# A change to a kernel

A Trainium2 kernel in Tile. Each change is traced through the code before it is run; then its result is given, and at the end why.

## The inputs

From the reference program:

~~~python
D_MODEL = 1024
BATCH = 1
SEQ = 512
DEPTH = 1
N_META = 16
SSM_WIDTH = D_MODEL // 2
SSM_GROUP = 16
SSM_GROUPS = SSM_WIDTH // SSM_GROUP
SSM_STATE = 64
MLSTM_WIDTH = D_MODEL // 2
MLSTM_HEADS = 4
MLSTM_HEAD_DIM = MLSTM_WIDTH // MLSTM_HEADS
MLSTM_CHUNK = 64
QK_CONV = 4
FFN_DIM = 2816
FFN_CONV = 3
NORM_EPS = 1e-6
PAD_LOG_INPUT_GATE = -1e4
IN_WIDTHS = (SSM_WIDTH, MLSTM_WIDTH, MLSTM_WIDTH, MLSTM_WIDTH, MLSTM_WIDTH, MLSTM_HEADS, MLSTM_HEADS, D_MODEL, D_MODEL)
IN_SPLITS = tuple(int(s) for s in np.cumsum(IN_WIDTHS)[:-1])
N_IN = int(sum(IN_WIDTHS))
HEAD_DIM = 64
N_HEADS = D_MODEL // HEAD_DIM
N_MOBA = N_HEADS // 4
N_FOX = (N_HEADS - N_MOBA) // 2
N_DIL = N_HEADS - N_MOBA - N_FOX
N_ALIBI = N_MOBA + N_DIL
MOBA_BLOCK = 256
MOBA_TOPK = 3
MOBA_QCHUNK = 32
FOX_QBLOCK = 128
DIL_PAIRS = ((128, 1), (512, 4), (2048, 16))
DIL_BLOCK = 128
D_FF = 4 * D_MODEL
QKV_COLS = 3 * D_MODEL
FOX_GATE_COLS = N_FOX * HEAD_DIM
W_MOBA = N_MOBA * HEAD_DIM
EPS = 1e-6
def setup_inputs(seed=0):
    out = dict(first_inputs(seed))
    for name, value in second_inputs(seed + 1).items():
        if name != "x":
            out[name + "_2"] = value
    return out
def setup_inputs(seed=0):
    import zlib
    import numpy as np
    out = dict(_drawn_inputs(seed))
    spreads = {}
    factors = {'g_mix_post': 3.292,
     'ssm_lambda_re': 8.0,
     'b_qk_conv': 4.444,
     'g_head_norm': 3.896,
     'g_ffn_pre': 3.214,
     'g_ffn_post': 4.757,
     'b_ffn_conv': 4.746,
     'attn_norm_2': 5.109,
     'b_forget_2': 3.489,
     'q_gain_2': 8.0,
     'k_gain_2': 8.0,
     'out_gain_2': 6.346,
     'mlp_norm_2': 4.356}
    for name, (base, spread) in spreads.items():
        noise = np.random.default_rng([zlib.crc32(name.encode()), seed]).standard_normal(out[name].shape)
        drawn = base * np.exp(spread * noise) if base else spread * noise
        out[name] = __import__('jax').numpy.asarray(drawn.astype(out[name].dtype))
    for name, factor in factors.items():
        out[name] = (out[name] * factor).astype(out[name].dtype)
    return out
~~~

## The kernel

This version passes the check below. Parts that the changes do not touch are left out, as marked.

~~~python
import math
from contextlib import ExitStack
import numpy as np
import concourse.bass as bass
import concourse.tile as tile
from concourse import mybir
from concourse._compat import with_exitstack
F = mybir.dt.float32
R = mybir.dt.float32r
I32 = mybir.dt.int32
AF = mybir.ActivationFunctionType
OP = mybir.AluOpType
PSUM = bass.MemoryType.PSUM
D = 1024
L = 528
S = 512
HF = 258
EPS = 1e-6
NEG = -1e30
G, NP, GH, NCH = 32, 64, 16, 66
VEC = {}
_n = 0
# ... lines 23 to 30 left out
NVEC = _n
def layout(i):
# ... lines 33 to 37 left out
    def cols(a):
        a = a.reshape(-1)
        return a.reshape(-1, 128).T
    vec = np.zeros((128, NVEC), f4)
    def put(name, a):
        b, e = VEC[name]
        vec[: a.shape[0], b : b + a.shape[1]] = a
# ... lines 45 to 64 left out
    cr, ci = (i[k][0].transpose(2, 0, 1) for k in ("ssm_c_re", "ssm_c_im"))
    o["ssm"] = np.stack([np.concatenate(p, axis=0).reshape(128, G * GH)
                         for p in ((br, bi), (bi, br), (cr, ci), (ci, cr))], axis=1)
    def tiles(w):
        k, m = w.shape
        return w.reshape(k // 128, 128, m // 128, 128).transpose(2, 1, 0, 3).reshape(m // 128, 128, k)
# ... lines 71 to 88 left out
    def tok(w):
        return w.reshape(8, 128, 256).transpose(1, 0, 2).reshape(128, 2048)
# ... lines 91 to 107 left out
OUT_SHAPE = (8, 128, S)
class Core:
    def __init__(self, tc, ctx, I, O, dbg=False):
        self.dbg = dbg
        self.wpx, self.wi = None, 0
        self.tc, self.nc, self.I, self.O, self.ctx = tc, tc.nc, I, O, ctx
        nc = tc.nc
        self.cp = ctx.enter_context(tc.tile_pool(name="const", bufs=1))
        self.wp = ctx.enter_context(tc.tile_pool(name="weights", bufs=2))
        self.xp = ctx.enter_context(tc.tile_pool(name="xn", bufs=1))
        self.sp = ctx.enter_context(tc.tile_pool(name="small", bufs=2))
        self.sp.tile([128, 8], F, name="pad", bufs=1)
        self.ones = self.cp.tile([128, 1], F, name="ones")
        nc.vector.memset(self.ones, 1.0)
        self.vec = self.cp.tile([128, NVEC], F, name="vec")
        nc.scalar.dma_start(self.vec, I["vec"])
        warm = self.cp.tile([128, 1], F, name="warm")
        nc.scalar.activation(warm, self.ones, AF.Square)
        self.idn = self.cp.tile([128, 128], F, name="idn")
# ... lines 127 to 129 left out
        self.xh = self.xp.tile([128, 8, L], R, name="xh")
        self.xl = self.xp.tile([128, 8, L], R, name="xl")
        self.x2h, self.x2l = (x.rearrange("p k n -> p (k n)")[:, : 8 * S].rearrange("p (k n) -> p k n", n=S)
                              for x in (self.xh, self.xl))
    def v(self, name, c=0, n=1, p=128):
        b = VEC[name][0]
        return self.vec[:p, b + c : b + c + n]
    def split_w(self, src, n, eng=None, parts=None):
        nc = self.nc
        self.wi += 1
        wp = self.wpx if self.wpx is not None and self.wi % 2 else self.wp
        raw = self.wp.tile([128, 1024], F, name="wr", tag="wr", bufs=3)
        dst = raw[:, :n]
        nc.sync.dma_start(dst if len(src.shape) == 2 else dst.rearrange("p (m k) -> p m k", m=src.shape[1]), src)
        hi, lo = parts or (wp.tile([128, 1024], R, name=nm, tag=nm, bufs=2) for nm in ("wh", "wl"))
        nc.scalar.copy(hi[:, :n], raw[:, :n])
        (eng or nc.vector).tensor_sub(lo[:, :n], raw[:, :n], hi[:, :n].bitcast(F))
        return hi.rearrange("p (k m) -> p k m", m=128), lo.rearrange("p (k m) -> p k m", m=128)
    def mm3(self, outs, w, kt, xh, xl, first=True, last=True, order=None):
        hi, lo = w
        order = order or range(kt)
        for k in order:
            for t, (a, x) in enumerate(((hi, xh), (hi, xl), (lo, xh))):
                for p, o in enumerate(outs):
                    self.mm = self.nc.tensor.matmul(o, a[:, k, :], x(k, p), start=first and k == order[0] and t == 0,
                                                    stop=last and k == order[-1] and t == 2)
    def rsqrt(self, v, n):
        nc, sp = self.nc, self.sp
        i = sp.tile([128, n], I32, name="rs_i", tag=f"rs_i{n}")
# ... lines 159 to 161 left out
        h = sp.tile([128, 2, n], F, name="rs_h", tag=f"rs_h{n}")
        a = sp.tile([128, n], F, name="rs_a", tag=f"rs_a{n}")
        for it, (p, q) in enumerate(((0.703952253, 2.38924456 * 0.703952253), (0.5 * 1.000000317, 1.5 * 1.000000317))):
# ... lines 165 to 167 left out
            y2 = sp.tile([128, n], F, name="rs_y", tag=f"rs_y{n}")
# ... lines 169 to 171 left out
    def tok_rstd(self, ps, acc, starts, scale=1.0 / D, spin=None):
        nc, n = self.nc, len(starts)
        for i, a in enumerate(acc):
            last = self.tok_sum(ps, a, starts, i == 0, i == len(acc) - 1)
            if spin is not None and spin[i]:
                self.spin(*spin[i], last)
        return self.tok_finish(ps, n, scale)
    def tok_sum(self, ps, a, starts, first, last):
        for j, s in enumerate(starts):
            ins = self.nc.tensor.matmul(ps[:, j : j + 1], a[:, s : s + 128], self.ones, start=first and j == 0,
                                        stop=last, skip_group_check=True)
        return ins
    def tok_finish(self, ps, n, scale=1.0 / D):
        nc = self.nc
        v = self.sp.tile([128, n], F, name="ms", tag=f"ms{n}")
        nc.vector.tensor_scalar(v, ps[:, :n], scale, EPS, op0=OP.mult, op1=OP.add)
        return self.rsqrt(v, n)
    def bcast_cols(self, cols, placed):
        for j, o in placed:
            ins = self.nc.tensor.transpose(o, cols[:, j : j + 1].to_broadcast([128, 128]), self.idn)
        return ins
    def spin(self, ps, n, after=None):
        with self.tc.issue_after(after.ins) if after is not None else ExitStack():
            for _ in range(n):
                self.nc.tensor.matmul(ps[:, :128], self.idn, self.idn, start=True, stop=True, skip_group_check=True)
    def exp_small(self, x, n):
        nc, sp = self.nc, self.sp
        def t(nm, d=F):
            return sp.tile([128, n], d, name=nm, tag=f"{nm}{n}", bufs=1)
# ... lines 201 to 217 left out
HEADTOK = (14, 270)
def mixer(c):
    nc, tc, I = c.nc, c.tc, c.I
    V, A, P = nc.vector, nc.scalar, nc.gpsimd
    xh, xl = c.xh, c.xl
    with ExitStack() as ctx:
        mp = ctx.enter_context(tc.tile_pool(name="mix", bufs=1))
        c.m4 = mp.tile([128, 128], F, name="m4")
        c.mB = mp.tile([16, 128], F, name="mB")
# ... lines 227 to 229 left out
        pd, pm = c.pd, c.pm
        def dense_ps():
            return pd.tile([128, 2, 512], F, name="d", tag="d")
        def misc():
            return pm.tile([128, 512], F, name="m", tag="m")
        hp = ctx.enter_context(tc.tile_pool(name="heads", bufs=1))
        dr = ctx.enter_context(tc.tile_pool(name="restack", bufs=2, space=bass.MemoryType.DRAM))
        fctx = ctx.enter_context(ExitStack())
        fs = fctx.enter_context(tc.tile_pool(name="front", bufs=1))
        ssm = Ssm(c, hp, fs, misc, dr)
        with tc.tile_pool(name="xin", bufs=7, side="right") as xi:
            xts = []
            wgh = Mlstm.gate_weights(c, hp)
            for k in range(8):
                xt = xi.tile([128, L], F, name="xt")
                nc.sync.dma_start(xt, I["hT"][k])
                if k == 7:
                    w0 = c.split_w(I["w1"][0], 1024)
# ... lines 248 to 252 left out
            for k in range(8):
                sq = xi.tile([128, L], F, name="sq", tag="sq" if k % 2 else f"acc{k}", bufs=2 if k % 2 else 1)
# ... lines 255 to 260 left out
        rstd = mp.tile([128, L], F, name="rstd")
        rst2 = mp.tile([128, 2, HF], F, name="rst2")
# ... lines 263 to 270 left out
        def proj_full(idx, w=None):
            w = w or c.split_w(I["w1"][idx], 1024)
            ps = dense_ps()
            c.mm3([ps[:, 0, :264], ps[:, 1, :264]], w, 8,
                  lambda k, p: xh[:, k, 264 * p : 264 * p + 264], lambda k, p: xl[:, k, 264 * p : 264 * p + 264])
            return ps
        def proj_part(src, n=1024, a=None, b=None):
            w = c.split_w(src, n)
            ps = dense_ps()
            if a is None:
                fa = lambda k, p: xh[:, k, HEADTOK[p] : HEADTOK[p] + HF]
                fb = lambda k, p: xl[:, k, HEADTOK[p] : HEADTOK[p] + HF]
            else:
                fa, fb = (lambda k, p: a[:, k, p]), (lambda k, p: b[:, k, p])
            c.mm3([ps[:, 0, :HF], ps[:, 1, :HF]], w, n // 128, fa, fb)
            return ps
        fs2 = fctx.enter_context(tc.tile_pool(name="front2", bufs=1))
        ssm.fs2 = fs2
        ml = Mlstm(c, hp, misc, rstd, proj_full, proj_part, rst2)
        ml.wgh = wgh
        ml.gates()
        ssm.load()
        coeffs, first, root = ssm.coeffs(), ml.proj(0), c.root
        for m in range(4):
            with tc.high_priority():
                w = c.split_w(I["w1"][m], 1024) if m else w0
            ps = proj_full(m, w)
            u = fs2.tile([128, 8, NCH], F, name="u", tag="sa", bufs=2)
            for p in range(2):
                V.tensor_tensor(u[:, ::-1, 33 * p : 33 * p + 33].rearrange("p j c -> p c j"),
                                ps[:, p, :264].rearrange("p (c j) -> p c j", j=8),
                                rstd[:, 264 * p : 264 * p + 264].rearrange("p (c j) -> p c j", j=8), op=OP.mult)
            ssm.load_u(m, u)
            with tc.issue_after(root.ins) if m else ExitStack():
                if m < 2:
                    next(coeffs, None)
        ssm.pads()
        for m in range(4):
            next(first, None)
            ssm.prep(m)
            if m:
                ssm.inputs(m - 1)
        ssm.inputs(3)
        ssm.recur()
        ssm.powers()
        first = ml.proj(1)
        ml.rows(fs2)
        for m in range(4):
            next(first, None)
            with tc.issue_after(ml.last.ins):
                ssm.ctable(m)
            with tc.issue_after(c.mm.ins):
                ssm.intra(m)
        for _ in first:
            pass
        fctx.close()
        bctx = ctx.enter_context(ExitStack())
        bp = bctx.enter_context(tc.tile_pool(name="yb", bufs=1))
        ybh = bp.tile([128, 4, 2, HF], R, name="ybh")
        ybl = bp.tile([128, 4, 2, HF], R, name="ybl")
        cctx = ctx.enter_context(ExitStack())
        ml.cp = cctx.enter_context(tc.tile_pool(name="core", bufs=1))
        ml.consts()
        gp = cctx.enter_context(tc.tile_pool(name="gates", bufs=1))
        yctx = ctx.enter_context(ExitStack())
        yp = yctx.enter_context(tc.tile_pool(name="ya", bufs=1, side="right"))
        ya = hp.tile([128, 2, 4, 2, HF], R, name="ya", tag="A17")
        yah, yal = ya[:, 0], ya[:, 1]
        mgh = hp.tile([128, 8, 2, HF], R, name="mgh", tag="B18")
        mgl = [None] * 8
        def glu():
            yas = yield from ssm.back(yp)
            for m in range(4):
                for p in range(2):
                    t = yas[:, m, HEADTOK[p] : HEADTOK[p] + HF]
                    A.copy(yah[:, m, p], t)
                    V.tensor_sub(yal[:, m, p], t, yah[:, m, p].bitcast(F))
            yield
            for m in range(4):
                ps = proj_part(I["wglu"][m], 512, yah, yal)
                sg = yp.tile([128, 2, HF], F, name="sg", tag="sg", bufs=2)
                A.activation(sg, ps[:, :, :HF], AF.Sigmoid)
# ... lines 353 to 356 left out
            for m in range(4):
                for p in range(2):
                    t = yas[:, m, HEADTOK[p] : HEADTOK[p] + HF]
                    A.copy(yah[:, m, p], t)
                    V.tensor_sub(yal[:, m, p], t, yah[:, m, p].bitcast(F))
        def merge(m):
            sig = []
            for j in range(2):
                ps = proj_part(I["w1"][20 + 2 * m + j])
                own = m == 0 or m == 1 and j == 0
                sg = (gp if own else hp).tile([128, 2, HF], F, name=f"sg{j}", tag=f"sig{m}{j}" if own else "sig",
                                              bufs=1 if own else 7)
                V.tensor_mul(sg, ps[:, :, :HF], rst2)
                A.activation(sg, sg, AF.Sigmoid)
                sig.append(sg)
            yield
            for j, (a, b) in enumerate(((yah, yal), (ybh, ybl))):
                ps = proj_part(I["wab"][m, j], 512, a, b)
                V.tensor_mul(sig[j], ps[:, :, :HF], sig[j])
            P.tensor_add(sig[0], sig[0], sig[1])
            A.copy(mgh[:, m], sig[0])
            mgl[m] = hp.tile([128, 2, HF], R, name="mgl", tag="qkv", bufs=11)
            V.tensor_sub(mgl[m], sig[0], mgh[:, m].bitcast(F))
        side = glu()
        weave([ml.core(0, ybh, ybl), ml.proj(2)])
        weave([ml.core(1, ybh, ybl), ml.proj(3)])
        pipe = [merge(m) for m in range(8)]
        weave([ml.core(2, ybh, ybl)], side, pipe[:2], limit=3, skip=1)
        weave([ml.core(3, ybh, ybl)], side, pipe[2:4])
        for _ in side:
            pass
        for m in range(9):
            if 3 < m < 8:
                next(pipe[m])
            if m:
                for _ in pipe[m - 1]:
                    pass
# ... lines 394 to 396 left out
        rp = c.ctx.enter_context(tc.tile_pool(name="resid", bufs=1, side="right"))
        c.x1 = y = rp.tile([128, 8, 2, HF], F, name="x1")
        rp.tile([128, 72], F, name="rpad")
        c.wpx = c.fctx.enter_context(tc.tile_pool(name="fweights", bufs=2, side="right"))
        op = ctx.enter_context(tc.tile_pool(name="merge", bufs=2))
# ... lines 402 to 411 left out
        for m in range(8):
            xr = op.tile([128, 2, HF], F, name="xr", tag="xr", bufs=4)
            for p in range(2):
                nc.sync.dma_start(xr[:, p], I["hT"][m][:, HEADTOK[p] : HEADTOK[p] + HF])
            t = op.tile([128, 2, HF], F, name="pt", tag="pt", bufs=2)
            for p, ps in enumerate((pa, pb)):
                V.scalar_tensor_tensor(t[:, p], y[:, m, p], c.v("g_mix_post", m), ps[:, 2 * p : 2 * p + HF],
                                       op0=OP.mult, op1=OP.mult)
# ... lines 420 to 428 left out
        with tc.high_priority():
            ffn_rstd = pre.finish(misc(), (0, 128, 256, 384, 388))
            rr = c.xp.tile([128, 2, HF], F, name="ffn_rstd", tag="rrow")
# ... lines 432 to 437 left out
    return rr
def weave(gens, side=None, once=(), limit=99, skip=0):
    live, once = list(gens), list(once)
    while live or once:
        for g in list(live):
            if next(g, live) is live:
                live.remove(g)
        skip -= 1
        if side is not None and limit > 0 and skip < 0:
            next(side, None)
            limit -= 1
        if once:
            next(once.pop(0))
class SumSq:
    def __init__(self, c, pool, n, count, eng=None, direct=1):
        self.c, self.pool, self.n, self.count, self.k, self.direct = c, pool, n, count, 0, direct
        self.eng = eng or c.nc.gpsimd
        self.parts = []
    def add(self, y, a=1):
        c = self.c
        if self.k == 0:
            sq = self.pool.tile([128, self.n], F, name="nacc", tag="nacc", bufs=1)
        elif self.direct > 1 and self.k >= self.count - self.direct:
            sq = self.pool.tile([128, self.n], F, name="ndir", tag="tab", bufs=3)
        else:
            sq = self.pool.tile([128, self.n], F, name="nsq", tag="nsq", bufs=2)
# ... lines 464 to 470 left out
    def __init__(self, c, pool, n, count=8, eng=None, direct=1):
        super().__init__(c, pool, n, count, eng, direct)
# ... lines 473 to 488 left out
    def __init__(self, c, pool, n, g, direct=1):
        super().__init__(c, pool, n, 8, direct=direct)
        self.g = g
    def part(self, k, x, a=slice(0, 2)):
        c, nc = self.c, self.c.nc
        if self.n == S:
            h, l = (t[:, k].rearrange("p (a b) -> p a b", a=2)[:, a] for t in (c.x2h, c.x2l))
        else:
            h, l = (t[:, k].rearrange("p (a b) -> p a b", a=2)[:, a, :HF] for t in (c.xh, c.xl))
        nc.scalar.activation(h, x[:, a], AF.Copy, scale=c.v(self.g, k))
        nc.vector.scalar_tensor_tensor(l, x[:, a], c.v(self.g, k), h.bitcast(F), op0=OP.mult, op1=OP.subtract)
    def split(self, k, x):
        self.part(k, x)
        self.add(x, 2)
    def finish(self, ps, starts):
        return self.c.tok_rstd(ps, self.parts, starts)
class Ssm:
    def __init__(self, c, pool, front, misc, dram):
        self.c, self.ss, self.misc, self.dr = c, front, misc, dram
        self.hp = pool
        ss = front
        self.rb = ss.tile([128, 2, G, GH], F, name="ssm_b", tag="t4", bufs=2)
        self.rc = ss.tile([128, 2, G, GH], F, name="ssm_c")
        self.CA = pool.tile([128, G, 9, GH], F, name="CA", tag="B18")
        self.X = pool.tile([128, 2, G, NCH], F, name="X", tag="A17")
        self.Yi = pool.tile([128, G, NCH], F, name="Yi")
        self.AR = pool.tile([128, 2, 2, G], F, name="AR")
        self.U, self.ws, self.tm = {}, {}, {}
    def pads(self):
        ss, dram = self.ss, self.dr
        z = ss.tile([GH, 8, 112], F, name="z", tag="t4", bufs=2)
        self.c.nc.vector.memset(z, 0.0)
        self.kd = []
        for i in range(4):
            kd = dram.tile([GH, 8, 240], F, name="kd", tag=f"kd{i}", bufs=1)
            self.c.nc.scalar.dma_start(kd[:, :, :112], z)
            self.kd.append(kd)
    def load(self):
        nc, I = self.c.nc, self.c.I
        nc.sync.dma_start(self.rb.rearrange("p a g h -> p a (g h)"), I["ssm"][:, 0:2])
        nc.sync.dma_start(self.rc.rearrange("p a g h -> p a (g h)"), I["ssm"][:, 2:4])
    def t32(self, nm, n=G, dt=F):
        return self.ss.tile([128, n], dt, name=nm, tag=f"sm{n}", bufs=13)
    def coeffs(self):
        c, nc, ss = self.c, self.c.nc, self.ss
        V, A = nc.vector, nc.scalar
# ... lines 535 to 558 left out
        pr = ss.tile([128, 9, G], F, name="pr")
        pi = ss.tile([128, 9, G], F, name="pi")
# ... lines 561 to 564 left out
        for lo, n in ((1, 1), (2, 2), (4, 4)):
# ... lines 566 to 569 left out
            m1 = ss.tile([128, 4, G], F, name="m1", tag="cm", bufs=2)
# ... lines 571 to 573 left out
            m2 = ss.tile([128, 4, G], F, name="m2", tag="cm", bufs=2)
# ... lines 575 to 595 left out
        self.BB1 = ss.tile([128, G, GH], F, name="BB1")
        self.BB2 = ss.tile([128, G, GH], F, name="BB2")
        m3 = ss.tile([128, G, GH], F, name="m3", tag="m34")
        def bc(x):
            return x.unsqueeze(2).to_broadcast([128, G, GH])
        rc = self.rc[:, 0].rearrange("p g h -> p (g h)")
        V.tensor_scalar_mul(rc, rc, sg)
# ... lines 603 to 605 left out
        m4 = ss.tile([128, G, GH], F, name="m4", tag="m34")
# ... lines 607 to 611 left out
        self.pis = ss.tile([128, 9, G], F, name="pis")
# ... lines 613 to 617 left out
    def powers(self):
        V = self.c.nc.vector
        self.pin = self.fs2.tile([128, 9, G], F, name="cpow", tag="ws", bufs=2)
        V.tensor_scalar_mul(self.pin.rearrange("p e g -> p (e g)"), self.pi.rearrange("p e g -> p (e g)"), -1.0)
    def table(self, eng, out, tmp, x1, x2, p1, p2, gs, e0, ne):
        n = 8
        shp = [128, n, ne, GH]
        def xb(x):
            return x[:, gs : gs + n].unsqueeze(2).to_broadcast(shp)
        def pb(p):
            return p[:, e0 : e0 + ne, gs : gs + n].rearrange("p e g -> p g e").unsqueeze(3).to_broadcast(shp)
        eng.tensor_tensor(tmp, xb(x2), pb(p2), op=OP.mult)
        eng.tensor_tensor(out, xb(x1), pb(p1), op=OP.mult)
        eng.tensor_tensor(out, out, tmp, op=OP.add)
    def load_u(self, m, u):
        nc = self.c.nc
        U = self.U[m] = self.hp.tile([128, 8, NCH], F, name="U", tag="qkv", bufs=11)
        ud = self.dr.tile([8, 128, NCH], F, name="ud", tag="ud")
        nc.scalar.dma_start(ud.rearrange("r p c -> p r c"), u)
        nc.scalar.dma_start(U.rearrange("p g c -> p (g c)"), ud.rearrange("r (h g) c -> (r h) (g c)", g=8))
    def prep(self, m):
        c, nc, ss, misc = self.c, self.c.nc, self.ss, self.misc
        V, A = nc.vector, nc.scalar
        gs = 8 * m
        wt = ss.tile([128, 8, 8, GH], F, name="wt", tag="t4", bufs=2)
        tmp = ss.tile([128, 8, 8, GH], F, name="tmp", tag="tt", bufs=1)
        self.table(V, wt, tmp, self.BB1, self.BB2, self.pr, self.pis, gs, 0, 8)
        self.kernel(m, wt)
        ws = self.fs2.tile([128, 8, 128], F, name="ws", tag="ws", bufs=2)
        for q in range(2):
            ps = misc()
            for j in range(4):
                nc.tensor.transpose(ps[:, 128 * j : 128 * j + 128],
                                    wt[:, 4 * q + j].rearrange("p e h -> p (e h)"), c.idn)
            A.copy(ws[:, 4 * q : 4 * q + 4].rearrange("p g m -> p (g m)"), ps)
        self.ws[m] = ws
    def inputs(self, m):
        c, nc, misc = self.c, self.c.nc, self.misc
        A = nc.scalar
        gs, U, ws = 8 * m, self.U[m], self.ws[m]
# ... lines 658 to 666 left out
    def ctable(self, m):
        tmp = self.ss.tile([128, 8, 9, GH], F, name="tmp", tag="t4", bufs=2)
        self.table(self.c.nc.vector, self.CA[:, 8 * m : 8 * m + 8], tmp, self.rc[:, 0], self.rc[:, 1], self.pr, self.pin,
                   8 * m, 0, 9)
    def kernel(self, m, wt):
        c, nc, misc = self.c, self.c.nc, self.misc
        V, A = nc.vector, nc.scalar
        gs = 8 * m
        kt = self.fs2.tile([128, 8, GH], F, name="kt", tag="kt", bufs=2)
        ps = misc()
        for j in range(8):
            nc.tensor.matmul(ps[:, GH * j : GH * j + GH], wt[:, j].rearrange("p e h -> p (e h)"),
                             self.rc[:, 0, gs + j], start=True, stop=True)
        A.copy(kt.rearrange("p g h -> p (g h)"), ps[:, : 8 * GH])
        dm = self.fs2.tile([GH, 8, GH], F, name="dm")
        V.tensor_mul(dm, c.idn[:GH, :GH].unsqueeze(1).to_broadcast([GH, 8, GH]),
                     c.v("d_t", gs, 8, GH).unsqueeze(2).to_broadcast([GH, 8, GH]))
        V.tensor_add(kt[:GH], kt[:GH], dm)
        kd = self.kd[m]
        nc.sync.dma_start(bass.AP(tensor=kd.tensor, offset=kd.offset + 112,
                                  ap=[[GH, 8], [1920, GH], [240, 8], [1, GH]]), kt)
        tm = self.tm[m] = self.fs2.tile([128, 8, 128], F, name="tm", tag="tm", bufs=4)
        nc.scalar.dma_start(tm, bass.AP(tensor=kd.tensor, offset=kd.offset,
                                        ap=[[16, 8], [1920, GH], [240, 8], [1, 128]]))
    def intra(self, m):
        nc, misc, A = self.c.nc, self.misc, self.c.nc.scalar
        gs, U, tm = 8 * m, self.U[m], self.tm.pop(m)
        for q in range(2):
            ps = misc()
            for j in range(4):
                nc.tensor.matmul(ps[:, NCH * j : NCH * j + NCH], tm[:, 4 * q + j], U[:, 4 * q + j],
                                 start=True, stop=True)
            A.copy(self.Yi[:, gs + 4 * q : gs + 4 * q + 4].rearrange("p g c -> p (g c)"), ps[:, : 4 * NCH])
    def recur(self):
        P, X = self.c.nc.gpsimd, self.X
        for k in range(1, NCH - 1):
            a = self.hp.tile([128, 2, 2, G], F, name="ra", tag="ra", bufs=2)
            b = self.hp.tile([128, 2, G], F, name="rb", tag="rb", bufs=2)
            P.tensor_tensor(a, self.AR, X[:, :, :, k - 1].unsqueeze(1).to_broadcast([128, 2, 2, G]), op=OP.mult)
            P.tensor_tensor(b, a[:, 0], a[:, 1, ::-1], op=OP.add)
            P.tensor_tensor(X[:, :, :, k], X[:, :, :, k], b, op=OP.add)
    def back(self, yp):
        c, nc, misc = self.c, self.c.nc, self.misc
        V, A = nc.vector, nc.scalar
        yas = yp.tile([128, 4, L], F, name="yas")
        for m in range(4):
            gs = 8 * m
            ys = yp.tile([128, 8, NCH], F, name="ys", tag="ys")
# ... lines 715 to 723 left out
            yt = yp.tile([128, 8, NCH], F, name="yt", tag="yt")
            yd = self.dr.tile([8, 128, NCH], F, name="yd", tag="ud")
# ... lines 726 to 731 left out
class Mlstm:
    TS = (0, 128, 256, 384, 400)
    SS = (0, 128, 256, 384, 512)
    PO = (0, 528, 928, 1200, 1344)
    def __init__(self, c, pool, misc, rstd, proj_full, proj_part, rst2):
        self.c, self.hd, self.misc, self.rstd, self.rst2 = c, pool, misc, rstd, rst2
        self.proj_full, self.proj_part = proj_full, proj_part
        self.ready = {}
    @staticmethod
    def gate_weights(c, hd):
        nc = c.nc
        V, A = nc.vector, nc.scalar
        raw = hd.tile([128, 8, 8], F, name="wgr")
        nc.scalar.dma_start(raw.rearrange("p k m -> p (k m)"), c.I["wg"])
        hi = c.wp.tile([128, 8, 128], R, name="wgh", tag="wh", bufs=2)
        V.memset(hi.bitcast(F), 0.0)
        for d, s in ((0, 4), (32, 0)):
            A.copy(hi[:, :, d : d + 4], raw[:, :, s : s + 4])
            V.tensor_sub(hi[:, :, 64 + d : 68 + d], raw[:, :, s : s + 4], hi[:, :, d : d + 4].bitcast(F))
        return hi
    def gates(self):
        c, nc, hd, misc = self.c, self.c.nc, self.hd, self.misc
        V, A, P = nc.vector, nc.scalar, nc.gpsimd
# ... lines 755 to 761 left out
        self.f = f = hd.tile([4, L], F, name="f", tag="qkv", bufs=11)
        self.li = li = hd.tile([4, L], F, name="li", tag="qkv", bufs=11)
# ... lines 764 to 769 left out
    def rows(self, fs2):
        c, nc, hd, misc = self.c, self.c.nc, self.hd, self.misc
        V, A, P = nc.vector, nc.scalar, nc.gpsimd
        def row(nm):
            return hd.tile([4, L], F, name=nm, tag="h2", bufs=3)
        f, li = (fs2.tile([4, L], F, name=nm, tag="sa", bufs=2) for nm in ("f2", "li2"))
        V.tensor_mul(f, self.f, self.rstd[0:4])
        V.tensor_mul(li, self.li, self.rstd[0:4])
        V.tensor_scalar_add(f, f, c.v("bg_f", 0, 1, 4))
        V.tensor_scalar_add(li, li, c.v("bg_i", 0, 1, 4))
        lf = c_log_sigmoid(c, row, f, L)
        B = hd.tile([4, L], F, name="B", tag="qkv", bufs=11)
        V.tensor_tensor_scan(B, lf, lf, 0.0, op0=OP.add, op1=OP.bypass)
        V.tensor_sub(li, li, B)
        cm = hd.tile([4, L], F, name="cm")
        V.tensor_tensor_scan(cm, li, li, 0.0, op0=OP.max, op1=OP.max)
        V.tensor_add(B, B, cm)
        V.tensor_scalar_mul(cm, cm, -1.0)
        self.nM = cm
        ps = misc()
        for i in range(5):
            s = self.SS[i]
            n = min(128, L - s)
            nc.tensor.transpose(ps[:n, 4 * i : 4 * i + 4], li[:, s : s + n], c.idn[:4, :4])
            t = self.TS[i]
            nc.tensor.transpose(ps[:, 32 + 4 * i : 36 + 4 * i], B[:, t : t + 128], c.idn[:4, :4])
        self.Ac = hd.tile([128, 5, 4], F, name="Ac")
        acf = self.Ac.rearrange("p i h -> p (i h)")
        A.copy(acf[:, :16], ps[:, :16])
        A.copy(acf[:16, 16:20], ps[:16, 16:20])
        self.em = hd.tile([128, 5, 4], F, name="em")
        A.activation(self.em.rearrange("p i h -> p (i h)"), ps[:, 32:52], AF.Exp, scale=-1.0)
    def consts(self):
        c, nc, cp = self.c, self.c.nc, self.cp
        self.Vt = cp.tile([128, 5, 132], F, name="Vt")
        nc.vector.memset(self.Vt[:, :, 128:129], 1.0)
        self.m4, self.mB = c.m4, c.mB
    def conv(self, ps, ch, out):
        c, nc, hd = self.c, self.c.nc, self.hd
        V, A, P = nc.vector, nc.scalar, nc.gpsimd
        cv = hd.tile([128, 3 + L], F, name="cv", tag="h2", bufs=3)
        V.memset(cv[:, :3], 0.0)
        self.last = V.tensor_mul(cv[:, 3:].rearrange("p (a b) -> p a b", a=2), ps[:, :, :264],
                                 self.rstd.rearrange("p (a b) -> p a b", a=2))
        y = hd.tile([128, L], F, name="cy", tag="h2", bufs=3)
        A.activation(y, cv[:, 3:], AF.Identity, scale=c.v("w_qk", 4 * ch + 3), bias=c.v("b_qk", ch))
        for i in (2, 1, 0):
            V.scalar_tensor_tensor(y, cv[:, i : i + L], c.v("w_qk", 4 * ch + i), y, op0=OP.mult, op1=OP.add)
        A.activation(out, y, AF.Silu)
    def proj(self, h):
        c, nc, hd = self.c, self.c.nc, self.hd
        V, A = nc.vector, nc.scalar
        q = hd.tile([128, L], F, name="q", tag="qkv", bufs=11)
        self.conv(self.proj_full(4 + 4 * h), h, q)
        yield
        k = hd.tile([128, L], F, name="k", tag="qkv", bufs=11)
        self.conv(self.proj_full(5 + 4 * h), 4 + h, k)
        yield
        ps = self.proj_full(6 + 4 * h)
        v = hd.tile([128, L], F, name="v", tag="qkv", bufs=11)
        self.last = V.tensor_mul(v.rearrange("p (a b) -> p a b", a=2), ps[:, :, :264],
                                 self.rstd.rearrange("p (a b) -> p a b", a=2))
        yield
        ps = self.proj_part(c.I["w1"][7 + 4 * h])
        sg = hd.tile([128, 2, HF], F, name="so", tag="sig", bufs=7)
        self.last = V.tensor_mul(sg, ps[:, :, :HF], self.rst2)
        A.activation(sg, sg, AF.Sigmoid)
        self.ready[h] = (q, k, v, sg)
    def core(self, h, ybh, ybl):
        c, nc, hd, cp, misc = self.c, self.c.nc, self.hd, self.cp, self.misc
        V, A = nc.vector, nc.scalar
# ... lines 841 to 848 left out
        nb = cp.tile([128, L], F, name="nb", tag="nb", bufs=1)
        nm = cp.tile([128, 640], F, name="nm", tag="nm", bufs=1)
# ... lines 851 to 860 left out
        Pt = cp.tile([128, 1472], F, name="Pt", tag="Pt", bufs=1)
        sc = 128.0 ** -0.5
        for i in range(5):
            s, t0 = self.SS[i], (128 * i if i < 4 else 400)
            n, w = min(128, L - s), L - t0
            d = cp.tile([128, L], F, name="dw", tag="dw", bufs=2)
# ... lines 867 to 886 left out
        msn = hd.tile([128, 5], F, name="msn", tag="c5", bufs=8)
        den = hd.tile([128, 5], F, name="den", tag="c5", bufs=8)
        hb = cp.tile([128, 5, 128], F, name="hb", tag="hb", bufs=1)
# ... lines 890 to 894 left out
        r = hd.tile([128, 5], F, name="rr", tag="c5", bufs=8)
# ... lines 896 to 898 left out
        w2 = hd.tile([128, 5], F, name="w2", tag="c5", bufs=8)
# ... lines 900 to 909 left out
        for o, j in ((pa[:, 0:128], 0), (pa[:, 128:256], 1), (pa[:, 256:384], 2), (pb[:, 0:128], 2),
                     (pb[:, 128:256], 3), (pb[:, 144:272], 4)):
            nc.tensor.transpose(o, hb[:, j], c.idn)
        for p, t in enumerate((pa, pb)):
            V.scalar_tensor_tensor(sg[:, p], t[:, 14:272], c.v("g_head", h), sg[:, p], op0=OP.mult, op1=OP.mult)
        A.copy(ybh[:, h], sg)
        V.tensor_sub(ybl[:, h], sg, ybh[:, h].bitcast(F))
def c_log_sigmoid(c, row, f, n):
    V, A = c.nc.vector, c.nc.scalar
    e, w = row("ls_e"), row("ls_w")
    V.scalar_tensor_tensor(e, f, -1.0, f, op0=OP.mult, op1=OP.min)
    A.activation(e, e, AF.Exp)
    V.tensor_scalar_add(w, e, 1.0)
    V.scalar_tensor_tensor(e, w, -1.0, e, op0=OP.add, op1=OP.subtract)
    A.activation(w, w, AF.Ln)
    V.tensor_sub(w, w, e)
    V.scalar_tensor_tensor(e, f, 0.0, w, op0=OP.min, op1=OP.subtract)
    return e
def res(c, m):
    return c.x1[:, m, :, 2:HF]
def res_update(c, pool, m, y, g, rs, pre):
    V, P = c.nc.vector, c.nc.gpsimd
    t = pool.tile([128, S], F, name="ru", tag="ru", bufs=2)
# ... lines 933 to 944 left out
def ffn_products(c, f):
    def half(x):
        return lambda k, p: x[:, k, 264 * p : 264 * p + HF]
    def inner(x):
        return lambda k, p: x[:, k].rearrange("p (a b) -> p a b", a=2)[:, :, 2:HF]
    w = c.split_w(c.I["wgu"][f, 0], 1024)
    g = c.pd.tile([128, 2, 512], F, name="fg", tag="d")
    c.mm3([g[:, 0, :HF], g[:, 1, :HF]], w, 8, half(c.xh), half(c.xl))
    w = c.split_w(c.I["wgu"][f, 1], 1024)
    u = c.pm.tile([128, 512], F, name="fm", tag="m")
    c.mm3([u.rearrange("p (a b) -> p a b", a=2)], w, 8, inner(c.xh), inner(c.xl))
    return g, u
def ffn(c, rr):
    nc, tc, I = c.nc, c.tc, c.I
    V, A, P = nc.vector, nc.scalar, nc.gpsimd
    xh, xl = c.xh, c.xl
    with ExitStack() as ctx:
        fp = ctx.enter_context(tc.tile_pool(name="ffn", bufs=2))
        pd, pm = c.pd, c.pm
        ah = fp.tile([128, 11, S], R, name="ah", bufs=1)
        al = fp.tile([128, 11, S], R, name="al", bufs=1)
        y = fp.tile([128, 8, S], F, name="fy", bufs=1)
        post = PostNorm(c, fp, S)
        for ch in range(2):
            for j in range(11):
# ... lines 970 to 975 left out
                gs = fp.tile([128, 2, HF], F, name="gs")
                V.tensor_mul(gs, ps[:, :, :HF], rr)
                a = fp.tile([128, 2, 256], F, name="ga")
# ... lines 979 to 983 left out
                t = fp.tile([128, 2, 256], F, name="gt")
# ... lines 985 to 989 left out
            for m in range(8):
                ps = pm.tile([128, 512], F, name="fm", tag="m")
# ... lines 992 to 1000 left out
        rs = pm.tile([128, 512], F, name="fm", tag="m")
        post.finish(pm.tile([128, 512], F, name="fm", tag="m"), [rs], spins=(4, 8, 10),
                    idle=pm.tile([128, 512], F, name="fm", tag="m"))
# ... lines 1004 to 1006 left out
        cols = pre.finish(pm.tile([128, 512], F, name="fm", tag="m"), (0, 128, 256, 384))
        keep_rstd(c, cols, pm.tile([128, 512], F, name="fm", tag="m"))
def keep_rstd(c, cols, ps):
    V, A = c.nc.vector, c.nc.scalar
    c.rcol = c.cp.tile([128, 4], F, name="rcol")
    c.rcol2 = c.cp.tile([128, 4], F, name="rcol2")
    V.tensor_copy(c.rcol, cols)
    V.tensor_mul(c.rcol2, cols, cols)
    c.rrow = c.xp.tile([128, S], F, name="rrow", tag="rrow")
    c.bcast_cols(cols, [(j, ps[:, 128 * j : 128 * j + 128]) for j in range(4)])
    A.copy(c.rrow, ps)
def attn(c):
    nc, tc, I = c.nc, c.tc, c.I
    V, A, P = nc.vector, nc.scalar, nc.gpsimd
    xh, xl = c.x2h, c.x2l
    with ExitStack() as ctx:
        ap = ctx.enter_context(tc.tile_pool(name="attn", bufs=2))
        pd = c.pd
        po_ = c.po
        pm = ctx.enter_context(tc.tile_pool(name="apm", bufs=2, space=PSUM))
        def dense():
            return pd.tile([128, 512], F, name="ad", tag="ad")
        def scores():
            return pm.tile([128, 512], F, name="as", tag="as", bufs=2)
        def turned():
            return pm.tile([128, 512], F, name="at", tag="at", bufs=2)
        oT = {}
        yh = ap.tile([128, 5, S], R, name="yh", bufs=1)
        yl = ap.tile([128, 5, S], R, name="yl", bufs=1)
        identb = ap.tile([128, 128], mybir.dt.bfloat16, name="identb", bufs=1)
        V.tensor_copy(identb, c.idn)
        maskb = ap.tile([128, 128], mybir.dt.bfloat16, name="maskb", bufs=1)
# ... lines 1039 to 1041 left out
        qg8 = ap.tile([128, 8], F, name="qg8", bufs=1)
        V.tensor_scalar_mul(qg8, c.v("q_gain", 0, 8), 0.125)
        dr = ctx.enter_context(tc.tile_pool(name="cumrow", bufs=1, space=bass.MemoryType.DRAM))
        def tokproj(src, pss):
            for kk in range(2):
                hi, lo = (x.rearrange("p k m -> p (k m)").rearrange("p (k m) -> p k m", m=256)
                          for x in c.split_w(src[:, 1024 * kk : 1024 * kk + 1024], 1024, None))
                for k4 in range(4):
                    k = 4 * kk + k4
                    for tt in range(4):
                        o = pss[tt // 2][:, 256 * (tt % 2) : 256 * (tt % 2) + 256]
                        for i, (x, w) in enumerate(((xh, hi), (xl, hi), (xh, lo))):
                            nc.tensor.matmul(o, x[:, k, 128 * tt : 128 * tt + 128], w[:, k4],
                                             start=k == 0 and i == 0 and tt % 2 == 0,
# ... lines 1056 to 1059 left out
        def values(ch):
            pss = [dense(), dense()]
            yield from tokproj(I["wqkv"][ch, 2], pss)
            vv = ap.tile([128, 4, 4, 2, 64], R, name="vv", tag="vv", bufs=2)
            for tt in range(4):
                p = pss[tt // 2][:, 256 * (tt % 2) : 256 * (tt % 2) + 256].rearrange("p (h d) -> p h d", d=64)
                A.activation(vv[:, tt, :, 0], p, AF.Copy, scale=c.rcol[:, tt : tt + 1])
                V.scalar_tensor_tensor(vv[:, tt, :, 1], p, c.rcol[:, tt : tt + 1], vv[:, tt, :, 0].bitcast(F),
                                       op0=OP.mult, op1=OP.subtract)
            vs[ch] = vv
            yield
        def qk(ch, s):
            pss = [dense(), dense()]
            yield from tokproj(I["wqkv"][ch, s], pss)
            ms = c.sp.tile([128, 16], F, name="qms", tag="qms")
            o = ap.tile([128, 4, 256], F, name="qn", tag="qn", bufs=3)
            for b in range(2):
                A.copy(o[:, 2 * b : 2 * b + 2].rearrange("p a b -> p (a b)"), pss[b])
                sq = ap.tile([128, S], F, name="sq", tag="nsq", bufs=2).rearrange("p (a b) -> p a b", b=64)
# ... lines 1079 to 1081 left out
            w = c.sp.tile([128, 16], F, name="qw", tag="qw")
# ... lines 1083 to 1094 left out
        def stacks(pair):
# ... lines 1096 to 1101 left out
            for e in range(2):
                me, ot = (slice(0, 64), slice(64, 128)) if e == 0 else (slice(64, 128), slice(0, 64))
                qs = ap.tile([128, S], R, name="qs", tag="qs", bufs=3)
                kh = ap.tile([128, S], R, name="kh", tag="kh", bufs=3)
                kl = ap.tile([128, S], R, name="kl", tag="kl", bufs=3)
# ... lines 1107 to 1119 left out
        def softmax(h):
            qs, kh, kl = st.pop(h)
            fox = 4 <= h < 10
            tab = ap.tile([128, S], F, name="tab", tag="tab", bufs=3)
            if fox:
                nc.sync.dma_start(tab, ncum[h - 4 : h - 3].to_broadcast([128, S]))
            else:
                nc.sync.dma_start(tab, I["tab"][h if h < 4 else h - 6])
            p = ap.tile([128, 1280], F, name="p", tag="p", bufs=3)
            mx = c.sp.tile([128, 4], F, name="mx", tag="mx")
            den = c.sp.tile([128, 4], F, name="den", tag="dn")
# ... lines 1131 to 1155 left out
        def mix(h):
            p = prob.pop(h)
            po = po_.tile([128, 512], F, name="ao", tag="ao")
            pair, e = divmod(h, 2)
            vv = vs[h // 4]
            for tiles_ in ((0,), (1, 3), (2,)):
# ... lines 1162 to 1166 left out
                ph = ap.tile([128, S], R, name="ph", tag="ph", bufs=2)
                first = tiles_ == (0,)
                pl = ap.tile([128, S], R, name="pl", tag="pl0" if first else "pl", bufs=1 if first else 2)
# ... lines 1170 to 1184 left out
            t = ap.tile([128, S], F, name="osum", tag="nsq", bufs=2)
            A.copy(t[r], po[f])
            if e == 0:
                oT[pair] = ap.tile([128, S], F, name="oT", tag="oT", bufs=3)
            V.tensor_add(oT[pair][r], po[r], t[r])
            yield
        def group(m):
            return (0, 2) if m < 2 else (2, 3) if m < 5 else (5, 3)
        def parts(b, n):
            if b == 2:
                return xh[:, b : b + n, :S], xl[:, b : b + n, :S]
            i = b and 2
            return yh[:, i : i + n], yl[:, i : i + n]
        norms, rows = {}, {}
        def finished(m):
# ... lines 1200 to 1205 left out
            if b == 2:
                t = ap.tile([128, S], F, name="og", tag="nsq", bufs=2)
# ... lines 1208 to 1213 left out
        def row(b):
            rs = norms.pop(b).finish(turned(), turned, 1.0 / (128 * group(b)[1]), (6 if b == 2 else 0, 0, 0))
            rows[b] = (c.xp.tile([128, S], F, name="orow", tag="rrow") if b == 2 else
                       ap.tile([128, S], F, name="orow", tag=f"orow{b}", bufs=1))
            A.copy(rows[b], rs)
        def out_weights(m, count, b):
            n = group(b)[1]
            w = c.split_w(I["wo2"][m : m + count, :, 128 * b : 128 * (b + n)].rearrange("m p k -> p m k"),
                          128 * n * count)
            return [[x[:, n * j : n * j + n] for x in w] for j in range(count)]
        def out_add(m, b, ps):
            t = ap.tile([128, S], F, name="ot", tag="ot", bufs=2)
            V.tensor_mul(t, ps, rows[b])
            (P if m % 2 or b != 2 else V).tensor_add(res(c, m), res(c, m), t.rearrange("p (a b) -> p a b", a=2))
        def out_parts(b, count, step):
            for m in range(8):
                if m % count == 0:
                    ws = out_weights(m, count, b)
                ps = dense()
                yield from slices(ps, ws[m % count], group(b)[1], *parts(b, group(b)[1]), step)
                out_add(m, b, ps)
                yield
        sig = {}
        def slices(ps, w, kt, a, b, step, order=None):
            hi, lo = w
            for i, k in enumerate(order or range(kt)):
                for t, (x, y) in enumerate(((hi, a), (hi, b), (lo, a))):
                    nc.tensor.matmul(ps, x[:, k], y[:, k, :S], start=i == 0 and t == 0, stop=i == kt - 1 and t == 2)
                if i % step == step - 1 and i < kt - 1:
                    yield
        gated = 0
        def gate(m):
            nonlocal gated
            ps = dense()
            yield from slices(ps, c.split_w(I["wgf"][m], 1024), 8, xh, xl, 2)
            sg = ap.tile([128, S], F, name="sgf", tag="sgf", bufs=3)
            V.tensor_mul(sg, ps, c.rrow)
            A.activation(sg, sg, AF.Sigmoid)
            sig[m] = sg
            gated += 1
            yield
        def forget():
            raw = ap.tile([128, 8, 6], F, name="wfr", bufs=1)
            nc.scalar.dma_start(raw.rearrange("p k m -> p (k m)"), I["wf"])
            hi = c.wp.tile([128, 8, 128], R, name="wfh", tag="wh", bufs=2)
# ... lines 1259 to 1265 left out
            def row(nm):
                return ap.tile([6, S], F, name=nm, tag="sgf", bufs=3)
# ... lines 1268 to 1276 left out
            d = dr.tile([6, S], F, name="ncum")
# ... lines 1278 to 1282 left out
        def fillers():
            nonlocal ncum
            yield from values(0)
            ncum = forget()
            yield
            for g in (qk(3, 0), qk(3, 1), values(3), qk(2, 0), qk(2, 1), values(2), qk(1, 0), qk(1, 1), values(1),
                      gate(0), gate(1), gate(2)):
                yield from g
            yield from out_parts(0, 4, 2)
            yield from out_parts(5, 2, 2)
        fill = fillers()
        def run(g):
            if g is not None:
                next(g, None)
# ... lines 1297 to 1323 left out
        for _ in fill:
            pass
        pre = PreNorm(c, ap, S, "mlp_norm", 0)
        def last_products(m):
            if m % 2 == 0:
                ws[:] = out_weights(m, 2, 2)
            ps = scores() if m in (3, 4) else dense()
            for _ in slices(ps, ws[m % 2], 3, *parts(2, 3), 99, (0, 2, 1)):
                pass
            return ps
# ... lines 1334 to 1344 left out
        early = [[ap.tile([128, 1280], R, name="wj", tag="p", bufs=3) for _ in range(2)]]
        pss = [dense() for _ in range(3)] + [po_.tile([128, 512], F, name="ao", tag="ao")]
# ... lines 1347 to 1350 left out
def up_product(c, j, ps, parts=None):
    w = c.split_w(c.I["wup"][j], 1024, parts=parts and [x[:, :1024] for x in parts])
    c.mm3([ps], w, 8, lambda k, p: c.x2h[:, k], lambda k, p: c.x2l[:, k], order=(0, 1, 5, 6, 7, 2, 3, 4))
    return ps
def mlp(c):
    nc, tc, I = c.nc, c.tc, c.I
    V, A, P = nc.vector, nc.scalar, nc.gpsimd
    xh, xl = c.xh, c.xl
    with ExitStack() as ctx:
        fp = ctx.enter_context(tc.tile_pool(name="mlp", bufs=3))
        c.wpx, c.wi = ctx.enter_context(tc.tile_pool(name="mweights", bufs=2)), 0
        pm = ctx.enter_context(tc.tile_pool(name="mpd", bufs=4, space=PSUM))
        count = iter(range(1000))
        def dense():
            i = next(count) % 8
            pool, nm = (pm, "mp") if i < 4 else (c.pd, "ad") if i < 7 else (c.po, "ao")
            return pool.tile([128, 512], F, name=nm, tag=nm)
        ah = fp.tile([128, 16, S], R, name="mah", bufs=1)
        al = fp.tile([128, 16, S], R, name="mal", bufs=1)
        for ch in range(2):
            for j in range(16):
# ... lines 1372 to 1376 left out
                t = fp.tile([128, S], F, name="mt")
# ... lines 1378 to 1381 left out
            for m in range(8):
# ... lines 1383 to 1387 left out
                for b, e in pieces:
# ... lines 1389 to 1391 left out
                    if ch == 1:
                        t = fp.tile([128, S], F, name="mo")
# ... lines 1394 to 1400 left out
def build(ctx, tc, I, O, dbg=False, stages=3):
    c = Core(tc, ctx, I, O, dbg)
    with ExitStack() as c.fctx:
        c.pd = c.fctx.enter_context(tc.tile_pool(name="pd", bufs=2, space=PSUM))
        c.pm = c.fctx.enter_context(tc.tile_pool(name="pm", bufs=4, space=PSUM))
# ... lines 1406 to 1412 left out
    with tc.tile_pool(name="apd", bufs=3, space=PSUM) as c.pd, tc.tile_pool(name="apo", bufs=1, space=PSUM) as c.po:
        attn(c)
        mlp(c)
def kernel(**inputs):
    import concourse.bacc as bacc
    from concourse.bass_utils import run_bass_kernel_spmd
    arrays = layout(inputs)
    nc = bacc.Bacc("TRN2", target_bir_lowering=False, num_devices=1, dynamic_dma_scratch_size=1024)
    I = {k: nc.dram_tensor(f"in_{k}_dram", v.shape, F, kind="ExternalInput").ap() for k, v in arrays.items()}
    O = {"out": nc.dram_tensor("out_0_dram", OUT_SHAPE, F, kind="ExternalOutput").ap()}
    with tile.TileContext(nc, schedule_with_timeline_sim=True) as tc:
        build(tc, I, O)
    r = run_bass_kernel_spmd(nc, [{f"in_{k}_dram": v for k, v in arrays.items()}], core_ids=[0])
    got = r.results[0]["out_0_dram"]
    return np.ascontiguousarray(got.reshape(D, S).T)[None]
~~~

## The check

Each version is built for the chip and then run in the instruction-level simulator with its race detector on. The run must end, and the outputs must be finite and agree with the reference within bounds. A version can fail by a data race, a semaphore race, a deadlock, NaN or inf, wrong values, a read of memory that it has not written, or a refusal by the build. The simulator fills memory that was never written with NaN and refuses most reads of bytes that still belong to an earlier tile. Tile gives a tile its slot at its first write; tiles of one tag take their slots in the order in which the code first writes them, while other ready work may be reordered; a deadlock over slots is found when the kernel is built. The race detector takes semaphore waits and drains, with what follows from them, as order. Queue order serves between TensorE's matmuls and transposes, except in the row-tile case below; on another engine it does not order a compute instruction's write after an earlier compute instruction's read, whatever the distance. It also counts as data races, when nothing orders them, two engines on one PSUM bank and 32-partition quadrant, reads included; two matmuls from different row tiles of one tiling mode into one bank and quadrant; and two Pool instructions in which different Q7 cores both read or both write the same 16 partitions, the cores being counted from each operand's start partition. A wait on an engine's compute instruction covers its earlier compute instructions. Most reads of SBUF or PSUM bytes last written under another tensor's name are refused, padding included.

## Change 1, to the kernel above

~~~diff
--- before.py
+++ after.py
@@ -315,8 +315,11 @@
         ssm.powers()
         first = ml.proj(1)
         ml.rows(fs2)
+        ssm.spread(0)
         for m in range(4):
             next(first, None)
+            if m < 3:
+                ssm.spread(m + 1)
             with tc.issue_after(ml.last.ins):
                 ssm.ctable(m)
             with tc.issue_after(c.mm.ins):
@@ -369,8 +372,8 @@
                 V.tensor_mul(sg, ps[:, :, :HF], rst2)
                 A.activation(sg, sg, AF.Sigmoid)
                 sig.append(sg)
-            yield
-            for j, (a, b) in enumerate(((yah, yal), (ybh, ybl))):
+            for j, a, b in ((1, ybh, ybl), (0, yah, yal)):
+                yield
                 ps = proj_part(I["wab"][m, j], 512, a, b)
                 V.tensor_mul(sig[j], ps[:, :, :HF], sig[j])
             P.tensor_add(sig[0], sig[0], sig[1])
@@ -381,16 +384,21 @@
         weave([ml.core(0, ybh, ybl), ml.proj(2)])
         weave([ml.core(1, ybh, ybl), ml.proj(3)])
         pipe = [merge(m) for m in range(8)]
-        weave([ml.core(2, ybh, ybl)], side, pipe[:2], limit=3, skip=1)
+        weave([ml.core(2, ybh, ybl)], side, pipe[:2], limit=2, skip=2)
         weave([ml.core(3, ybh, ybl)], side, pipe[2:4])
+        for m in range(4):
+            next(pipe[m])
+            next(side, None)
+        next(pipe[4])
         for _ in side:
             pass
-        for m in range(9):
-            if 3 < m < 8:
+        for m in range(8):
+            if 0 < m < 4:
+                next(pipe[m + 4])
+            if m > 3:
                 next(pipe[m])
-            if m:
-                for _ in pipe[m - 1]:
-                    pass
+            for _ in pipe[m]:
+                pass
         yctx.close()
         cctx.close()
         bctx.close()
@@ -634,7 +642,7 @@
         U = self.U[m] = self.hp.tile([128, 8, NCH], F, name="U", tag="qkv", bufs=11)
         ud = self.dr.tile([8, 128, NCH], F, name="ud", tag="ud")
         nc.scalar.dma_start(ud.rearrange("r p c -> p r c"), u)
-        nc.scalar.dma_start(U.rearrange("p g c -> p (g c)"), ud.rearrange("r (h g) c -> (r h) (g c)", g=8))
+        nc.sync.dma_start(U.rearrange("p g c -> p (g c)"), ud.rearrange("r (h g) c -> (r h) (g c)", g=8))
     def prep(self, m):
         c, nc, ss, misc = self.c, self.c.nc, self.ss, self.misc
         V, A = nc.vector, nc.scalar
@@ -685,9 +693,11 @@
         kd = self.kd[m]
         nc.sync.dma_start(bass.AP(tensor=kd.tensor, offset=kd.offset + 112,
                                   ap=[[GH, 8], [1920, GH], [240, 8], [1, GH]]), kt)
+    def spread(self, m):
+        kd = self.kd[m]
         tm = self.tm[m] = self.fs2.tile([128, 8, 128], F, name="tm", tag="tm", bufs=4)
-        nc.scalar.dma_start(tm, bass.AP(tensor=kd.tensor, offset=kd.offset,
-                                        ap=[[16, 8], [1920, GH], [240, 8], [1, 128]]))
+        self.c.nc.sync.dma_start(tm, bass.AP(tensor=kd.tensor, offset=kd.offset,
+                                           ap=[[16, 8], [1920, GH], [240, 8], [1, 128]]))
     def intra(self, m):
         nc, misc, A = self.c.nc, self.misc, self.c.nc.scalar
         gs, U, tm = 8 * m, self.U[m], self.tm.pop(m)
~~~

### Trace

1. The diff, hunk by hunk.
   - Mixer, second projection loop: `ssm.spread(0)` before the loop and `ssm.spread(m + 1)` inside it. Touches tag `tm` (4 slots) and DRAM `kd0..kd3`.
   - `merge`: one yield becomes two, the order becomes `(1, ybh, ybl)` then `(0, yah, yal)`. Touches tags `sig` (7), `d` (2), `wr`, `wh`, `wl`.
   - Driver: side limit and skip change. New loop runs `next(pipe[m])` and `next(side, None)` for m 0..3, then `next(pipe[4])`, then a drain of `side`. The last loop is renumbered, with `next(pipe[m + 4])` for m 1..3.
   - `load_u`: the `U` load moves from the scalar queue to sync.
   - `kernel` loses the `tm` read, now in `spread` on the sync queue.

2. Is `tm` read from `kd` before `kd` is complete? `kernel(m)` writes `kt` at `kd.offset + 112`, and `pads` writes columns 0 to 111. Both precede every `spread` in the code, since `ssm.prep(m)` runs for all four m in the earlier loop. The access pattern and the tensor are unchanged, so the tracked write-then-read dependency carries over. Two DMAs on one queue are not ordered by the queue, as the Trainium skill's DMA page warns, but the wait here comes from Tile's dependency on the DRAM tile.

3. Does each `intra(m)` find its `tm`? `spread(0)` precedes m=0; trip 0 makes tm1, trip 1 tm2, trip 2 tm3, and trip 3 makes none. `self.tm.pop(m)` gets 0,1,2,3. Four tiles fit four slots. `self.fs2` is set before use and closes only at `fctx.close()`. The reference to `self.c.nc.sync` is valid. Closed.

4. `U` load on sync: it reads `ud`, written by `nc.scalar.dma_start(ud...)`. `ud` is a Tile tile, so the read takes a semaphore wait on the write; changing the issuing engine leaves that wait required. Sync then waits on `u`, which depends on weights loaded earlier on that same queue; no later sync DMA is needed for it in the printed lines.

5. Do the generator counts hold, given `next(pipe[m])` without a default? `merge` now has stage 1 (both sigmoids), stage 2 (the `ybh` product), stage 3 (the `yah` product, sum, `mgh`, `mgl`), and ends in stage 3.
   - pipe[0..3]: stage 1 in the weaves, stage 2 in the new loop, stage 3 in the last loop.
   - pipe[4]: stage 1 by `next(pipe[4])`, stage 2 by `if m > 3`, stage 3 by the drain.
   - pipe[5..7]: stage 1 at m=1,2,3, stage 2 at m=5,6,7, then stage 3.
   No `StopIteration` escapes.

6. Are the data of stage 2 and 3 ready? Stage 2 of pipe[0] comes after the weave that exhausts `ml.core(3, ...)`, so all four heads of `ybh` and `ybl` are written. Stage 3 reads `yah` and `yal` only after `for _ in side`, hence after the second write of them in `glu`. `mgh` shares `B18` with `CA`; its first write is in stage 3, after `back`. `back` is partly left out, yet it belongs to `side`, already drained.

7. Tag `sig`, 7 slots. Who holds them? `own` covers m=0 both j and m=1 with j=0, and those three lie in `gp`. The rest go to `hp` tag `sig`. `proj(h)` puts `so` there for h 0..3, taken through `self.ready[h]` in `core(h)`.
   - During the weave of `core(2)`: so2, so3, sig(1,1): 3 live.
   - During the weave of `core(3)`: so3, sig(1,1), (2,0), (2,1), (3,0), (3,1): 6 live.
   - After `core(3)`: `V.tensor_sub(ybl[:, h], sg, ...)` is the last printed use of so3, so 5 live.
   - `next(pipe[4])`: (4,0), (4,1): 7 live, full.

8. Does anything release one before pipe[5] needs it? Stage 2 for m 0..3 multiplies `sig[1]` in place and releases nothing, because `P.tensor_add(sig[0], sig[0], sig[1])` in stage 3 still reads both. Last loop, m=0: pipe[0] finishes, but its two tiles are `own` and live in `gp`. It frees no slot of `sig`. Then m=1: `next(pipe[5])` comes before `for _ in pipe[m]`. It writes sig(5,0) and sig(5,1) with all seven slots held by (1,1), (2,0), (2,1), (3,0), (3,1), (4,0), (4,1).

9. Could reordering save it, with stage 3 of pipe[1] moved ahead? That stage must free (1,1). Its product uses `ps = proj_part(I["wab"][m, j], 512, a, b)`, a tile of tag `d`. `c.pd` has `bufs=2`, and each tile is `[128, 2, 512]` fp32, that is 4096 bytes or 2 banks. Tag `d` is first written in code order: d for (5,0), d for (5,1), then d for stage 3 of pipe[1].
   - d(5,0) is freed only by `V.tensor_mul(sg, ps[:, :, :HF], rst2)` into sig(5,0), which waits for a `sig` slot.
   - d(5,1) is freed only by the multiply into sig(5,1), which waits for a further slot.
   - d of pipe[1] stage 3 needs one of those two slots.
   - The `sig` slot needs the `P.tensor_add` of pipe[1], which needs that product.
   The chain closes: sig(5,0) → stage 3 of m=1 → third `d` slot → multiply into sig(5,0). Other ready work cannot break it, since the order within tag `d` is fixed, and every later release of `sig` (m=2, 3, 4) needs a later `d` tile as well.

10. Does the old order disagree with that count? There pipe[4] began at m=4 after pipe[0], pipe[1] and pipe[2] had finished, with (3,0), (3,1), (4,0), (4,1) live: 4 of 7. The old peak was 6 or 7 with so2 and so3 in the weaves. So 7 sufficed before, and the new driver asks for 9 at m=1. PSUM cannot lend room: `pd` 4 banks and `pm` 4 banks fill the 8 that the Trainium skill gives.

11. Remaining places. Weight tags `wr`, `wh`, `wl` rotate as before, and `qkv` with 11 slots takes `mgl` only in stage 3. Side steps in `back` and `glu` are partly left out, but no unseen line can release (1,1) or (2..4), which are local to `merge`.

12. Weighing. The DMA moves and the generator counts hold. The slot cycle over `sig` and `d` is independent of timing and is met when slots are assigned, before any run. The expected result is a deadlock reported at the build, at stage 1 of pipe[5].

Verdict before the run: it deadlocks (chance of passing: 4 in 100).

### Result

The version deadlocked.

~~~text
DeadlockException: Deadlock detected!
Tile sg0_3797 (needed by I-3798, InstTensorTensor from kernel.py::372) is waiting for a slot of tag 'sig' of pool 'heads' (bufs=7); all of that tag's slots are held by sg0_2996, sg0_3147, sg0_3645, sg1_2779, sg1_3054, sg1_3205, sg1_3703.
Tile d_3864 (needed by I-3865, InstMatmult from kernel.py::154) is waiting for a slot of tag 'd' (without tag= or offset=, a tile's tag is its name) of pool 'pd' (bufs=2); all of that tag's slots are held by d_3748, d_3806.
Tile wh_3954 (needed by I-3956, InstTensorCopy from kernel.py::145) is waiting for a slot of tag 'wh' (without tag= or offset=, a tile's tag is its name) of pool 'weights' (bufs=2); all of that tag's slots are held by wh_3860, wh_3896.
Tile wr_4104 (needed by I-4105, InstDMACopy from kernel.py::143) is waiting for a slot of tag 'wr' (without tag= or offset=, a tile's tag is its name) of pool 'weights' (bufs=3); all of that tag's slots are held by wr_3952, wr_4010, wr_4046.
If the tiles on a line above must be live at the same time, raise bufs= for their tag or give some of them another tag.
  line 1433, in kernel: with tile.TileContext(nc, schedule_with_timeline_sim=True) as tc:
~~~

## Trying a fix

Steps 8 and 9 found this: `sg0_3797` is sig(5,0), the seven holders are (1,1), (2,0) to (4,1), and `d_3864` is the blocked third `d`. Two `sig` slots free before `next(pipe[5])` are enough for its stage 1; merges 1 and 2 free three, so the lookahead becomes two from m=3.

~~~diff
--- before.py
+++ after.py
@@ -394,6 +394,6 @@
             pass
         for m in range(8):
-            if 0 < m < 4:
-                next(pipe[m + 4])
+            if 2 < m < 6:
+                next(pipe[m + 2])
             if m > 3:
                 next(pipe[m])
~~~

At m=3 merges 0 to 2 are finished, so four `sig` tiles are live and pipe[5] makes six; pipe[6] at m=4 and pipe[7] at m=5 also reach six of seven. Every merge still takes its three stages in order, and `mgl` needs eight of eleven `qkv` slots. The remaining risk is a race or wrong value that the build deadlock hid, in the moved DMAs or the left-out side steps; that seems unlikely. Chance of passing: 85 in 100.

The patched version passed the check.

The run confirms that the order of starts is enough for the check; the patched version was not run on a chip. In code order all seven `sig` slots are still held when the last loop begins, until merge 1 finishes, and each start inside that loop brings the count to six. The patch cures the fault. It gives up some lookahead: merges 5, 6 and 7 start at m = 3, 4 and 5, not at 1, 2 and 3. The other hunks stand. The moved DMAs and `spread` passed with the rest, but no run tested them alone. No second place needs mending.

## Why change 1 failed

The rule that decides the case comes from the check's text: tiles of one tag are first written in the order of the code, so the last `d` tile of merge 1 cannot take a slot ahead of the two `d` tiles of merge 5. Those two are freed only by the multiplies into the `sig` tiles of merge 5, and the first of these waits for a slot that merge 1 frees only after it has had that last `d` tile. Before the change, the last loop started merge m and then finished merge m - 1, so merge 5 began with merges 0 to 3 finished and only merge 4 still holding its two `sig` tiles.

On a chip. The build stops while the instructions are being ordered, so no program exists and nothing reaches a chip.

The trace in hindsight. The forecast before change 1 was right. Steps 7 to 9 decided it: seven holders, none released by merge 0, and the cycle through tag `d`.

Step 10 is false in "The old peak was 6 or 7 with so2 and so3 in the weaves": in code order the peak is 6, reached in the weave of `core(3)` with the `so` tile of head 3 and five merge tiles. Its other counts, 4 live at the old m = 4 and 9 asked for at m = 1, recount correctly.

The moved DMAs and `spread` (steps 2 to 4) stand earlier in the code than the deadlock, and the failing version was never run, so its result does not test them. The patched version keeps those lines unchanged and passed, which agrees with those steps for the check. Step 6 leaned on `back`, which is partly left out; the pass brought no wrong value to light there.

To carry over. When a change splits pipelined generator stages or moves where they start, count the live tiles of each tag at every new start, leaving out those in another pool. Then check that the stage which frees a slot does not need a tile of a second tag queued behind the waiting one.
